# A change to a kernel

A Trainium2 kernel in raw Bass. Each change is traced through the code before it is run; then its result is given, and at the end why.

## The inputs

From the reference program:

~~~python
D_MODEL = 1024
BATCH = 1
SEQ = 512
DEPTH = 1
N_MIXERS = 2
RMS_EPS = 1e-6
DN_HEAD_DIM = 128
DN_HEADS = D_MODEL // DN_HEAD_DIM
DN_WIDTH = DN_HEADS * DN_HEAD_DIM
DN_CONV = 4
DN_CHUNK = 64
DN_IN = 4 * DN_WIDTH + 2 * DN_HEADS
SWA_HEAD_DIM = 64
SWA_HEADS = D_MODEL // SWA_HEAD_DIM
SWA_KV_HEADS = SWA_HEADS // 8
SWA_GROUP = SWA_HEADS // SWA_KV_HEADS
SWA_QKV = (SWA_HEADS + 2 * SWA_KV_HEADS) * SWA_HEAD_DIM
WINDOW = 128
SWA_BLOCK = WINDOW
NUM_BUCKETS = 32
MAX_DISTANCE = 128
D_FF = 4 * D_MODEL
N_DN_LAYERS = (DEPTH + N_MIXERS - 1) // N_MIXERS
N_SWA_LAYERS = DEPTH // N_MIXERS
NSA_HEADS = 8
NSA_KV_GROUPS = 2
NSA_HPG = NSA_HEADS // NSA_KV_GROUPS
NSA_HEAD_DIM = 64
NSA_WIDTH = NSA_HEADS * NSA_HEAD_DIM
NSA_KV_WIDTH = NSA_KV_GROUPS * NSA_HEAD_DIM
CMP_BLOCK = 32
CMP_STRIDE = 16
CMP_HIDDEN = 128
SLC_BLOCK = 64
SLC_TOPK = 16
WINDOW_2 = 512
N_BRANCH = 3
FORCED_SCORE = 1.0e4
MLA_HEADS = 8
MLA_NOPE_DIM = 64
MLA_ROPE_DIM = 32
MLA_V_DIM = 64
Q_BLOCK = 128
def setup_inputs(seed=0):
    out = dict(first_inputs(seed))
    for name, value in second_inputs(seed + 1).items():
        if name != "x":
            out[name + "_2"] = value
    return out
def setup_inputs(seed=0):
    import zlib
    import numpy as np
    out = dict(_drawn_inputs(seed))
    spreads = {}
    factors = {'norm_mix': 2.87,
     'norm_mlp': 3.322,
     'norm_final': 3.005,
     'dn_norm_w': 4.762,
     'ada_b_2': 8.0,
     'norm_g_2': 8.0,
     'cmp_pos_2': 8.0,
     'cmp_k_w1_2': 7.184,
     'cmp_k_w2_2': 6.742,
     'q_norm_g_2': 8.0,
     'w_q_up_2': 3.256,
     'kv_norm_g_2': 8.0,
     'final_norm_g_2': 2.818}
    for name, (base, spread) in spreads.items():
        noise = np.random.default_rng([zlib.crc32(name.encode()), seed]).standard_normal(out[name].shape)
        drawn = base * np.exp(spread * noise) if base else spread * noise
        out[name] = __import__('jax').numpy.asarray(drawn.astype(out[name].dtype))
    for name, factor in factors.items():
        out[name] = (out[name] * factor).astype(out[name].dtype)
    return out
~~~

## The kernel

This version passes the check below. Parts that the changes do not touch are left out, as marked.

~~~python
import itertools
from contextlib import ExitStack
import numpy as np
import concourse.bass as bass
from concourse import mybir
P = 128
D = 1024
T = 512
KT = D // P
CH = T // P
H = 8
FF = 4 * D
# ... lines 13 to 41 left out
N_NSA, N_STEPS = 64, 96
# ... lines 43 to 51 left out
def step_fill(i):
    if i < 2:
        return 6, 0
    return 4, 1 if Z_FIRST <= i < N_NSA and i % 4 else 2
def unit_hooks():
    hooks, made = {}, 0
    for i in range(Z_LAST):
        made += sum(step_fill(i))
# ... lines 60 to 68 left out
JOBS = {"rot ks": ("dve", "sin ks"), "turn vs": ("dve", "post vs"), "rot q0": ("dve", "sin q0"),
# ... lines 70 to 74 left out
        "block scores 1": ("dve", "scaled 1"), "latent sums": ("dve", "latent base"), "block turned 0": ("act", "ev block 0"),
        "block turned 1": ("act", "ev block 1"), "latent root 0": ("dve", "cq 1"), "latent root 1": ("dve", "ckv"),
# ... lines 77 to 142 left out
def build(nc, A, out, const_cols, const2_cols):
# ... lines 144 to 146 left out
    with ctx:
# ... lines 148 to 325 left out
        for name in """ident_in const_in nm_in nm_tr nm_col ones_set ba_hi eps_set x_sq x_rms x_inv x_dg xtr xev rs_ps x_f h_hi h_lo vec_in vec_tr vec_col out_done w_hi w_lo w_used n_sq n_acc
# ... lines 327 to 334 left out
            e_sq e_add at_s at_mask at_max at_neg at_exp at_scale at_t at_tev at_lo at_o at_inv at_coef at_part at_done
# ... lines 336 to 342 left out
        STEPS = {
            "pe": ["mlp sums", "mlp across", "modulation", "positions turned", "square sums 2", "root 2 across",
                "rot ks", "turn vs", "rot q0", "turn gate", "rot kr", "rot kw", "turn vw", "square sums 1",
                "root 1 across", "rot q1", "swap k", "hidden k", "swap v", "hidden v", "rot q2", "second layer",
                "rotate kc", "rot q3", "block scores 0", "block scores 1", "latent sums", "block turned 0",
                "block turned 1", "latent root 0", "latent root 1", "block values 0", "block values 1",
# ... lines 349 to 370 left out
            "dve": ["mlp mean", "mlp inv", "mlp h 0", "mlp h 1", "mlp low 0", "mlp h 2", "mlp h 3", "mlp low 2",
# ... lines 372 to 376 left out
                "post kw", "post vw", "x base", "x normed 0", "x normed 1", "x normed 2", "sin q1", "post q1",
# ... lines 378 to 380 left out
                "sum inv", "coef", "probs", "latent base q", "latent base", "z 0", "cq 0", "cq 1", "ckv",
# ... lines 382 to 414 left out
        def after(eng, who, name):
            eng.wait_ge(s[who + "_steps"], step_count(who, name))
# ... lines 417 to 436 left out
        def step_key(i):
            if i < N_NSA:
                return "nsa", i // 16, i // 4 % 2, i // 8 % 2, i % 4
            return "mla", (i - N_NSA) // 4, None, None, i % 4
# ... lines 441 to 449 left out
        def combined(p):
            return (p + 1) // 4 if p < N_NSA // 2 else N_NSA // 8 + p - N_NSA // 2 + 1
# ... lines 452 to 496 left out
        def _(sp):
# ... lines 498 to 523 left out
            def decay_rows(use):
                if 2 <= use < H:
                    sp.wait_ge(s["clamped"], use - 1)
                elif use in (H, H + 1):
                    sp.wait_ge(s["clamped"], use - 1)
                elif use > H + 1:
# ... lines 530 to 550 left out
            for n in range(5, DN_UNITS + KT):
                if n < 8:
                    pass
                elif n < DN_UNITS:
# ... lines 555 to 614 left out
            def load_two(name):
# ... lines 616 to 622 left out
                elif name == "gk":
                    sp.dma_start(stage[:, slot, :, 0:MN], w_in2_T[:, :, AT_GATE:AT_GATE + MN]).then_inc(w_in[slot], 16)
                    sp.dma_start(stage[:, slot, :, MN:MD], w_in2_T[:, :, AT_KR:AT_KR + MR]).then_inc(w_in[slot], 16)
                elif name in ("oC", "oD"):
                    sp.dma_start(stage[:, slot, :, :].rearrange("p m c -> p (m c)"), w_out2_T[:, KH + 2 + (name == "oD"), :])\
                        .then_inc(w_in[slot], 16)
                elif name[0] == "o":
# ... lines 630 to 639 left out
            for name in UNITS2:
# ... lines 641 to 654 left out
                if name == "z6":
                    after(sp, "pe", "block turned 1")
# ... lines 657 to 672 left out
        def _(act):
# ... lines 674 to 801 left out
            def o_first(h, c):
# ... lines 803 to 805 left out
                elif h:
# ... lines 807 to 935 left out
            for m in range(KT):
                if m < KT - RING:
                    next_hi(U_MLP + (QUARTERS - 1) * 16 + KT + m, (U_MLP + m) % RING)
                elif m < KT - 1:
# ... lines 940 to 953 left out
            def taken(name):
# ... lines 955 to 959 left out
                elif name[0] == "c":
# ... lines 961 to 1019 left out
                kind, e, b, g, qt = step_key(i)
                keys, coef = (qt + 1) * P, ainv[:, i % 4:i % 4 + 1]
                act.wait_ge(s["at_inv"], i + 1)
                if kind == "nsa":
                    at = (g * 4 + e) * 3 + 1 + b
                    if i == 0:
                        after(act, "dve", "gates")
                    coef = acoef[:, i % 4:i % 4 + 1]
                    act.activation(coef, ainv[:, i % 4:i % 4 + 1], ACT.Copy, scale=gate2[:, qt, at:at + 1]).then_inc(s["at_coef"], 1)
                    act.wait_ge(s["at_coef"], i + 1)
                act.activation(prob[:, i % 2, 0:keys], prob[:, i % 2, 0:keys], ACT.Copy, scale=coef).then_inc(s["at_scale"], 1)
            def turned(i):
                act.wait_ge(s["at_t"], i + 1)
                if i >= 4:
                    act.wait_ge(s["at_o"], i // 2 - 1)
                act.activation(turned_tile(0, i), ps[:, 4, 0:(i % 4 + 1) * P], ACT.Copy).then_inc(s["at_tev"], 1)
            def block_tanh(w):
                name = f"hidden {'kv'[w]}"
                after(act, "pe", name)
                done(act.activation(hid[:, w, 0], aux_bank(name)[:, 0:2 * NCP].rearrange("p (g n) -> p g n", g=2),
                                    ACT.Tanh, scale=0.5), f"tanh {'kv'[w]}")
            def mix_high(k):
                after(act, "dve", f"mixed {k}")
                if k == 0:
                    act.wait_ge(s["w_used"], N2["z7"] + 1)
                done(act.activation(hhi[:, k], gated[:, k % 2], ACT.Copy), f"mix high {k}")
            def jobs(i):
                if i == 0:
                    value_high(1, "vw")
                if i == 2:
                    after(act, "pe", "root 1 across")
                    done(act.activation(rr1[:, :], aux_bank("root 1 across"), ACT.Copy), "ev root 1")
                if i in (12, 16):
                    block_tanh((12, 16).index(i))
                if i == 32:
                    after(act, "dve", "less max")
                    done(act.activation(csc[:, :, :], csc[:, :, :], ACT.Exp), "block exp")
                if i == 28:
                    after(act, "act", "ev cq1")
                    for w in range(2):
                        done(act.activation(csq[w][:, :], cn[:, w], ACT.Square), f"square cq{w}")
                if i == 32:
                    after(act, "act", "ev ckv")
                    done(act.activation(csq[2][:, :], cn[:, 2], ACT.Square), "square ckv")
                if i in (37, 38):
                    g = i - 37
                    after(act, "pe", f"block turned {g}")
                    done(act.activation(cpT[:, g], aux_bank(f"block turned {g}"), ACT.Copy), f"ev block {g}")
                if i in VALUE_STEP:
                    n = VALUE_STEP.index(i)
                    after(act, "pe", f"latent values {n}")
                    if n == 2:
                        after(act, "pool", "cos up 0")
                    if n == 4:
                        after(act, "dve", "mixed 3")
                    done(act.activation(v_mla[n // 4][:, n % 4, :, 0:DK], aux_bank(f"latent values {n}")[:, 0:4 * DK].rearrange("p (h d) -> p h d", h=4),
                                        ACT.Copy), f"latent values {n}")
                if i in ROPE_STEP:
                    g = ROPE_STEP.index(i)
                    after(act, "pe", f"q rope {g}")
                    if g:
                        after(act, "dve", "z 7")
                    done(act.activation(qraw[g][:, :], aux_bank(f"q rope {g}"), ACT.Copy), f"ev q rope {g}")
                for j in range(QH // 2):
                    for what, dst in enumerate((qm, km)):
                        if i == PAIR_STEP[j] + what:
                            name = f"{'qk'[what]} up {j}"
                            after(act, "pe", name)
                            if what and j < 2:
                                after(act, "pool", "key rows")
                            else:
                                act.wait_ge(s["at_s"], 32 * (j + 1) if j < 2 else N_NSA + 8 * (j - 1))
                            for r in range(2):
                                ins = act.activation(dst[group(r), 2 * j % 4 + r], aux_bank(name)[group(r)], ACT.Copy)
                            done(ins, f"ev {name}")
                if i in (70, 71):
                    for k in ((i - 70) * 2, (i - 70) * 2 + 1):
                        mix_high(k)
                if i in (76, 84, 92):
                    mix_high(4 + (76, 84, 92).index(i))
# ... lines 1100 to 1111 stand in the diff
                done(act.activation(hhi[:, KT - 1, tokens(x)], mixed(KT - 1)[:, tokens(x)], ACT.Copy), f"mix high {KT - 1} {x}")
            def squares(e, x):
                after(act, "pe", f"back {e} {x}")
                for c in (2 * x, 2 * x + 1):
                    if e:
                        after(act, "act", f"squares {e - 1} {c}")
                    done(act.activation(squared[:, c], ps[:, BACK_BANKS[e][x], c % 2 * BACK:(c % 2 + 1) * BACK],
                                        ACT.Square, accum_out=row_sums[:, c, e:e + 1]), f"squares {e} {c}")
            def out_root(x):
                after(act, "dve", f"row sums {x}")
                after(act, "act", "root table")
                done(act.activation(row_mean[:, 1, 2 * x:2 * x + 2], row_mean[:, 0, 2 * x:2 * x + 2], ACT.Sqrt,
                                    scale=1.0 / D, bias=K["eps"][:, 0:1]), f"out root {x}")
            def rows_scaled(c):
                after(act, "dve", f"out inv {c // 2}")
                done(act.activation(y[:, c, 0:D - BACK], y[:, c, 0:D - BACK], ACT.Copy, scale=row_mean[:, 2, c:c + 1]), f"y {c}")
            last_high(0)
            done(act.activation(row_mean[:, 3, 0:1], K["eps"][:, 0:1], ACT.Sqrt), "root table")
            last_high(1)
            for e in range(4):
                squares(e, 0)
            out_root(0)
            squares(0, 1)
            rows_scaled(0)
            squares(1, 1)
            rows_scaled(1)
            squares(2, 1)
            squares(3, 1)
            out_root(1)
            rows_scaled(2)
        @block.gpsimd
        def _(pool):
            def split_lo(n, slot, cols=P, ks=KT):
                pool.wait_ge(s["ba_hi"], 1) if known(n, 0) else pool.wait_ge(s["w_hi"], n)
                pool.tensor_tensor(wlo[:, slot, 0:ks, 0:cols], stage[:, slot, 0:ks, 0:cols], whi[:, slot, 0:ks, 0:cols],
                                   ALU.subtract).then_inc(s["w_lo"], 1)
            pool.memset(epsc[:, :], EPS).then_inc(s["eps_set"], 1)
            pool.memset(ones0[:, :], 1.0).then_inc(s["ones_set"], 1)
            for t in (lev32, lev64, inv, turned32, turned64):
                pool.memset(t[:, :, :], 0.0).then_inc(s["zeroed"], 1)
            pool.memset(invT[:, :, :, :], 0.0).then_inc(s["zeroed"], 1)
            pool.memset(blocks[:, :, :], 0.0).then_inc(s["zeroed"], 1)
            pool.memset(half_power[:, :], -0.5).then_inc(s["zeroed"], 1)
            pool.wait_ge(s["zeroed"], 8)
            pool.memset(blocks[:, :, :].rearrange("p r j -> p (r j)")[:, 0:BLK * BLK:BLK + 1], 1.0).then_inc(s["zeroed"], 1)
            pool.wait_ge(w_in[0], 16)
            pool.tensor_copy(whi[:, 0, :, 0:BA_N], stage[:, 0, :, 0:BA_N]).then_inc(s["ba_hi"], 1)
            split_lo(0, 0, BA_N)
            split_lo(1, 1)
            for n in range(2, 4):
                split_lo(n, n)
            def next_split(name):
                n = UNIT[name] + RING
                split_lo(n, n % RING)
            def clamp(h):
                pool.wait_ge(gcr_in[h % 2], h // 2 * 16 + 16)
                if h >= 2:
                    pool.wait_ge(s["low_ready"], h - 1)
                for c in range(CH):
                    ins = pool.tensor_scalar(dec[:, h % 2, c, :], gcrow[:, h % 2, c * P:(c + 1) * P], gcs[:, h, c:c + 1], 0.0,
                                             ALU.subtract, ALU.max)
                ins.then_inc(s["clamped"], 1)
            split_lo(RING, 0)
            for h in range(H):
                if h == 1:
                    clamp(0)
                if h:
                    clamp(h)
                next_split(f"k{h}")
            next_split("q0")
            next_split("v0")
            pool.wait_ge(s["k_norm"], 4 * H)
            pool.tensor_tensor(krs[:, :, :].rearrange("p h c -> p (h c)"), kss[:, :, :].rearrange("p h c -> p (h c)"),
                               half_power[:, :], ALU.pow).then_inc(s["k_root"], 1)
            for h in range(H - 2):
                next_split(f"z{h}")
            def out_low(h):
                pool.wait_ge(s["g_hi"], h + 1)
                pool.tensor_tensor(alo[0][:, h], gf[:, :], ahi[0][:, h], ALU.subtract).then_inc(s["g_lo"], 1)
            def out_power(h):
# ... lines 1192 to 1276 left out
            for i in range(N_STEPS):
                spine_units(i)
                if i == 1:
                    after(pool, "dve", "x base")
# ... lines 1281 to 1286 left out
                if i == 38:
                    after(pool, "dve", "latent base")
# ... lines 1289 to 1303 left out
        def _(dve):
# ... lines 1305 to 1667 left out
            for m in range(KT):
# ... lines 1669 to 1673 left out
                elif m < KT - 1:
# ... lines 1675 to 1702 left out
            after(dve, "pe", "positions turned")
# ... lines 1704 to 1811 left out
            def block_out(i, k):
                after(dve, "pe", f"block values {k}")
                dve.wait_ge(s["at_done"], combined((i - 5) // 2))
                done(dve.tensor_tensor(o_nsa[:, k, :], o_nsa[:, k, :], aux_bank(f"block values {k}"), ALU.add), f"block out {k}")
            def latent_base():
                after(dve, "pe", "latent sums")
                bank = aux_bank("latent sums")
                done(dve.tensor_scalar(lbase[:, 0:CH], bank[:, 0:CH], 4.0, EPS, ALU.mult, ALU.add), "latent base q")
                done(dve.tensor_scalar(lbase[:, CH:2 * CH], bank[:, CH:2 * CH], 8.0, EPS, ALU.mult, ALU.add), "latent base")
# ... lines 1821 to 1828 left out
            def mix(k):
                dve.wait_ge(s["at_done"], combined(N_NSA // 2 - 1 if k < 4 else N_NSA // 2 + 4 * (k - 3) - 1))
# ... lines 1831 to 1834 left out
            def out_sum(name):
# ... lines 1836 to 1840 left out
                elif name[1] != "A":
# ... lines 1842 to 1849 left out
            def most(i):
# ... lines 1851 to 1860 left out
                dve.tensor_scalar(aneg[:, c], amax[:, c], -(SCALE if i < N_NSA else SCALE_M), None, ALU.mult).then_inc(s["at_neg"], 1)
# ... lines 1862 to 1866 left out
            def turned_low(i):
                dve.wait_ge(s["at_tev"], i + 1)
                dve.tensor_tensor(turned_tile(1, i), ps[:, 4, 0:(i % 4 + 1) * P], turned_tile(0, i), ALU.subtract).then_inc(s["at_lo"], 1)
            def combine(p):
# ... lines 1871 to 1873 left out
                n, bank = combined(p), ps[:, 7, :] if kind == "nsa" else pair_cols(x)
# ... lines 1875 to 1883 left out
                dve.tensor_tensor(head_rows(p), head_rows(p), bank[DK:2 * DK], ALU.add).then_inc(s["at_done"], 1)
            def latent_low(n):
                after(dve, "act", f"latent values {n}")
                v = v_mla[n // 4][:, n % 4]
                done(dve.tensor_tensor(v[:, :, DK:2 * DK], aux_bank(f"latent values {n}")[:, 0:4 * DK].rearrange("p (h d) -> p h d", h=4),
                                       v[:, :, 0:DK], ALU.subtract), f"latent low {n}")
            def jobs(i):
                if i == 1:
                    value_low(1, "vw")
                if i - 1 in VALUE_STEP:
                    latent_low(VALUE_STEP.index(i - 1))
                if 3 <= i < 11:
                    k = i - 3
                    after(dve, "act", "ev root 1")
                    done(dve.scalar_tensor_tensor(out=xT[:, k], in0=xT[:, k], scalar=V["norm_final"][:, k:k + 1],
                                                  in1=rr1[:, :], op0=ALU.mult, op1=ALU.mult), f"x normed {k}")
                if i in (5, 17, 21):
                    q = (5, 17, 21).index(i) + 1
                    rotated(f"q{q}", q2T[:, q], ("kw", "q1", "q2")[q - 1])
                if i in (9, 10, 13, 14):
                    window((i - 9) // 4, (i - 9) % 4)
                if i in (12, 16):
                    hidden((12, 16).index(i))
                if i == 19:
                    block_keys()
                if i == 20:
                    block_keys_rotated()
                if i == 1:
                    after(dve, "pe", "square sums 1")
                    done(dve.tensor_scalar(xbase[:, 0:CH], ps[:, 4, 0:CH], 1.0, EPS, ALU.mult, ALU.add), "x base")
                if i in (27, 31):
                    block_scaled((27, 31).index(i))
                if i == 32:
                    block_less_max()
                if i == 37:
                    latent_base()
                if i == 33:
                    block_sums()
                if i == 34:
                    after(dve, "dve", "seen")
                    block_probs()
                if i in (41, 42, 43, 44):
                    block_out(i, i - 41)
                if i == 39:
                    after(dve, "pe", "latent root 0")
                    for w in range(2):
                        done(dve.scalar_tensor_tensor(out=cn[:, w], in0=cn[:, w], scalar=V["q_norm_g_2"][:, w:w + 1],
                                                      in1=aux_bank("latent root 0"), op0=ALU.mult, op1=ALU.mult), f"cq {w}")
                if i == 40:
                    after(dve, "pe", "latent root 1")
                    done(dve.scalar_tensor_tensor(out=cn[:, 2], in0=cn[:, 2], scalar=V["kv_norm_g_2"],
                                                  in1=aux_bank("latent root 1"), op0=ALU.mult, op1=ALU.mult), "ckv")
                if i in HOOKS and HOOKS[i][0] == "z":
                    z_silu(int(HOOKS[i][1]))
                if i - 2 in ROPE_STEP:
                    g = ROPE_STEP.index(i - 2)
                    after(dve, "pe", f"rot up {g}")
                    done(dve.tensor_tensor(rsin[:, :], aux_bank(f"rot up {g}"), table[:, 2], ALU.mult), f"sin up {g}")
                if i in (57, 58, 59, 65, 77, 78, 79, 82):
                    h = (57, 58, 59, 65, 77, 78, 79, 82).index(i)
                    after(dve, "dve", f"sin up {h // 4}")
                    after(dve, "pool", f"cos up {h // 4}")
                    dve.wait_ge(s["at_s"], 16 * (h + 1) if h < 4 else N_NSA + 4 * (h - 3))
                    r = group(1 - h % 2)
                    done(dve.tensor_tensor(qm[r, h % 4], rcos[r, :], rsin[r, :], ALU.add), f"q ready {h}")
                if i in (69, 70):
                    for k in range((i - 69) * 2, (i - 69) * 2 + 2):
                        mix(k)
                if i in (75, 83, 91):
                    mix(4 + (75, 83, 91).index(i))
            def last_mix(x):
                dve.wait_ge(s["at_done"], combined(N_STEPS // 2 - 2 + x))
                if x == 0:
                    after(dve, "pool", f"mix low {KT - 3}")
                done(dve.scalar_tensor_tensor(out=mixed(KT - 1)[:, tokens(x)], in0=out_tile(KT - 1)[:, tokens(x)], scalar=0.5,
                                              in1=zs2[:, KT - 1, tokens(x)], op0=ALU.mult, op1=ALU.mult), f"mixed {KT - 1} {x}")
            def last_low(x):
                after(dve, "act", f"mix high {KT - 1} {x}")
                done(dve.tensor_tensor(hlo[:, KT - 1, tokens(x)], mixed(KT - 1)[:, tokens(x)], hhi[:, KT - 1, tokens(x)], ALU.subtract),
                     f"mix low {KT - 1} {x}")
# ... lines 1964 to 1973 stand in the diff
                    out_sum(f"oB{i - A_FIRST - 17}")
                if 5 <= i and i % 2:
                    combine((i - 5) // 2)
                if i == N_STEPS:
                    for m in range(4):
                        last_sum("C", m)
                if i == N_STEPS + 1:
                    last_sum("C", 4)
                    last_sum("C", 5)
                    last_mix(0)
                    last_sum("C", 6)
                    last_sum("C", 7)
                    last_low(0)
                jobs(i)
            combine(N_STEPS // 2 - 1)
            def half_sum(m, x):
                after(dve, "pe", f"oD{m} {x}")
                after(dve, "dve", f"sum oC{m}")
                done(dve.scalar_tensor_tensor(out=xT[:, m, tokens(x)], in0=last_bank(m)[:, tokens(x)],
                                              scalar=mod[:, 2 * KT + m:2 * KT + m + 1], in1=xT[:, m, tokens(x)],
                                              op0=ALU.mult, op1=ALU.add), f"sum oD{m} {x}")
            def raw_rows(e, x):
                after(dve, "act", f"squares {e} {2 * x + 1}")
                dve.wait_ge(s["grow_in"], 16)
                done(dve.tensor_tensor(y[:, 2 * x:2 * x + 2, e * BACK:(e + 1) * BACK],
                                       ps[:, BACK_BANKS[e][x], :].rearrange("p (c f) -> p c f", c=2),
                                       bc_mid(grow[:, e * BACK:(e + 1) * BACK], 2), ALU.mult), f"raw {e} {x}")
            def row_sum(x):
                after(dve, "act", f"squares 3 {2 * x + 1}")
                done(dve.tensor_reduce(row_mean[:, 0, 2 * x:2 * x + 2], row_sums[:, 2 * x:2 * x + 2, :], AX.X, ALU.add), f"row sums {x}")
            def out_inverse(x):
                after(dve, "act", f"out root {x}")
                done(dve.reciprocal(row_mean[:, 2, 2 * x:2 * x + 2], row_mean[:, 1, 2 * x:2 * x + 2]), f"out inv {x}")
                after(dve, "dve", f"out inv {x}")
            def last_rows(c):
                done(dve.scalar_tensor_tensor(out=y[:, c, D - BACK:], in0=ps[:, BACK_BANKS[3][c // 2], c % 2 * BACK:(c % 2 + 1) * BACK],
                                              scalar=row_mean[:, 2, c:c + 1], in1=grow[:, D - BACK:], op0=ALU.mult, op1=ALU.mult),
                     f"y last {c}")
            half_sum(0, 0)
            half_sum(1, 0)
            last_mix(1)
            half_sum(2, 0)
            last_low(1)
            half_sum(3, 0)
            for m in range(4, KT):
                half_sum(m, 0)
                if m % 2 == 0:
                    raw_rows((m - 4) // 2, 0)
            half_sum(0, 1)
            raw_rows(2, 0)
            half_sum(1, 1)
            row_sum(0)
            half_sum(2, 1)
            half_sum(3, 1)
            out_inverse(0)
            last_rows(0)
            half_sum(4, 1)
            raw_rows(0, 1)
            half_sum(5, 1)
            last_rows(1)
            half_sum(6, 1)
            raw_rows(1, 1)
            half_sum(7, 1)
            raw_rows(2, 1)
            row_sum(1)
            out_inverse(1)
            last_rows(2)
            last_rows(3)
            done(dve.tensor_scalar(y[:, 3, 0:D - BACK], y[:, 3, 0:D - BACK], row_mean[:, 2, 3:4], None, ALU.mult), "y 3")
        @block.tensor
        def _(pe):
            def unit_parts(n, slot, hi, lo, width=P, ready=None, ks=range(KT), bank=None):
                pe.wait_ge(s["w_lo"], n + 1)
                bank = ps[0:width, slot % 2, :] if bank is None else bank
                todo = [(k, w, x) for k in ks for w, x in ((whi, hi), (wlo, hi), (whi, lo))]
                for i, (k, w, x) in enumerate(todo):
                    if ready is not None and i % 3 == 0:
                        ready(k)
                    mm = pe.matmul(bank, w[:, slot, k - ks[0], 0:width], x[:, k], start=(i == 0), stop=(i == len(todo) - 1))
                    if i == len(todo) - 1:
# ... lines 2054 to 2127 left out
            def consumed(n):
# ... lines 2129 to 2131 left out
                elif name[0] == "z":
# ... lines 2133 to 2193 left out
            def fill(n):
                some(stream, n)
                filled[0] += n
            def fill_to(n):
                fill(max(0, n - filled[0]))
# ... lines 2199 to 2263 left out
            def v_new(h, c):
# ... lines 2265 to 2270 left out
                elif c:
# ... lines 2272 to 2299 left out
            fill(24)
            level_32a(0)
            fill(6)
            level_32b(0)
            k_rows(0)
            fill(6)
            level_64a(0)
            fill(6)
            level_64b(0)
            fill(6)
# ... lines 2310 to 2313 left out
            for h in range(H):
# ... lines 2315 to 2317 left out
                fill(F_A)
# ... lines 2319 to 2321 left out
                fill(F_A)
# ... lines 2323 to 2326 left out
                fill(3 if ahead else F_A)
# ... lines 2328 to 2330 left out
                fill(3)
                o_first(h, 1)
                state_sum(h, 1)
                fill(F_A)
                o_rows(h, 1)
                state_read(h, 2)
                fill(F_A)
                v_new(h, 2)
                fill(3)
# ... lines 2340 to 2343 left out
                fill(F_A)
# ... lines 2345 to 2348 left out
                fill(3 if ahead else F_A)
# ... lines 2350 to 2352 left out
                fill(3)
                o_first(h, 3)
                o_rows(h, 3)
                fill(F_A)
                if ahead:
                    qk_products(g)
                    q_sums(g)
                    fill(F_A)
                    v_rows(g)
                    fill_to(48 * (g + 1))
            fill(15)
            out_turn(H - 1)
            fill(4 * 3 * (H - 1))
# ... lines 2366 to 2392 left out
            def up_units(q):
# ... lines 2394 to 2402 left out
                for m in range(first, KT):
                    if m < 2:
                        pe.wait_ge(s["res"], q * KT + KT - 1 + m)
                    elif not first or m > 2:
# ... lines 2407 to 2438 left out
            done(pe.transpose(ps[:, 4, P:P + CMP_HALF], cpos[0:CMP_HALF, :], ident[0:CMP_HALF, 0:CMP_HALF]),
                 "positions turned")
# ... lines 2441 to 2527 left out
            def block_turned(g):
                job = f"block turned {g}"
# ... lines 2530 to 2635 left out
                                   ready=(lambda k: after(pe, "pool", f"mix low {k}")) if m == 0 else None)
                for m in tiles:
                    after(pe, *UNIT_READER[UNITS2[UNITS2.index(f"oB{m}") - 2]])
                    yield from two(f"oB{m}", ks=range(KH, KH + 2),
                                   ready=(lambda k: after(pe, "pool", f"mix low {k}")) if m == 0 else None)
            def last_products(part, m):
                n, x = N2[f"o{part}"], KH + 2 + "CD".index(part)
                after(pe, "dve", f"sum o{part}{m - 2}" if m >= 2 else f"sum o{'BC'['CD'.index(part)]}{KT - 2 + m}")
                if m == 0:
                    pe.wait_ge(s["w_lo"], n + 1)
                    after(pe, "act", f"mix high {x}")
                for j, (w, h) in enumerate(((whi, hhi), (wlo, hhi), (whi, hlo))):
                    if m == 0 and j == 2:
                        after(pe, "pool" if part == "C" else "dve", f"mix low {x}")
                    mm = pe.matmul(last_bank(m), w[:, n % RING, m], h[:, x], start=(j == 0), stop=(j == 2))
                    if j == 2:
                        done(mm, f"o{part}{m}")
                    yield
            def last_fillers():
                for m in tiles:
                    yield from last_products("C", m)
            stream = itertools.chain(fillers(), out_fillers(), last_fillers())
            def fill(i, n):
                if i < Z_LAST or A_FIRST <= i:
                    some2(n)
            def jobs(i):
                if i == 0:
                    turn("vw")
                    square_sums_1()
                if i == 2:
                    job_free(pe, "root 1 across")
                    after(pe, "pool", "inv 1")
                    done(across(aux_bank("root 1 across"), nrec[:, CH:2 * CH]), "root 1 across")
                if i in (5, 17, 21):
                    rotate(f"q{(5, 17, 21).index(i) + 1}")
                if i in (9, 13):
                    swap((9, 13).index(i))
                if i in (12, 16):
                    hidden((12, 16).index(i))
                if i == 19:
                    second_layer()
                if i == 20:
                    rotate_kc()
                if 24 <= i < 32 and i % 2:
                    block_scores((i - 24) // 4, (i - 24) // 2)
                if 34 <= i < 38:
                    latent_sums(i - 34)
                if i in (37, 38):
                    block_turned(i - 37)
                if i in (39, 40):
                    latent_root(i - 39)
                if 41 <= i < 45:
                    block_values(i - 41)
                if i in VALUE_STEP:
                    latent_values(VALUE_STEP.index(i))
                if i in ROPE_STEP:
                    project_rope(ROPE_STEP.index(i))
                if i - 1 in ROPE_STEP:
                    project_rot(ROPE_STEP.index(i - 1))
                if i in PAIR_STEP:
                    project_q(PAIR_STEP.index(i))
                if i - 1 in PAIR_STEP:
                    project_k(PAIR_STEP.index(i - 1))
            def scores(i):
                kind, e, b, g, qt = step_key(i)
                if i >= 2:
                    pe.wait_ge(s["at_exp"], i - 1)
                bank = ps[:, 2 + i % 2, :]
                if kind == "nsa":
                    if qt == 0 and g == 0:
                        after(pe, "dve", f"post {('ks', 'kw')[b]}")
                        after(pe, "dve", f"post q{e}")
                    q, k = q2T[:, e, qt * P:(qt + 1) * P], kz[b][:, g, 0:(qt + 1) * P]
                else:
                    if qt == 0:
                        after(pe, "dve", f"q ready {e}")
                        after(pe, "act", f"ev k up {e // 2}")
                        pe.wait_ge(s["kr_in"], 64)
                    q, k = qm[:, e % 4, qt * P:(qt + 1) * P], km[:, e % 4, 0:(qt + 1) * P]
                pe.matmul(bank[:, 0:(qt + 1) * P], q, k, start=True, stop=True).then_inc(s["at_s"], 1)
# ... lines 2716 to 2721 stand in the diff
                    mm = pe.transpose(ps[:, 4, c * P:(c + 1) * P], prob[:, i % 2, c * P:(c + 1) * P], ident)
                mm.then_inc(s["at_t"], 1)
            def values(p):
                kind, e, b, g, x = pair_key(p)
                opens, shuts = kind == "mla" or (x, b) == (0, 0), kind == "mla" or (x, b) == (1, 1)
# ... lines 2727 to 2733 stand in the diff
                    after(pe, "dve", f"post {('vs', 'vw')[b]}")
                if p in (N_NSA // 2, N_NSA // 2 + 8):
                    after(pe, "dve", f"latent low {3 if p == N_NSA // 2 else 7}")
                for part in range(2):
                    t = turned_at(part, p)
                    both = t[:, 0:2 * n * P].rearrange("p (j c i) -> p j c i", j=2, c=n)
                    for c in range(n):
                        pe.matmul(bank.rearrange("p (j i) -> p j i", j=2), v_tile(p, c), both[:, :, c, :],
                                  start=opens and part == 0 and c == 0, stop=False)
                    mm = pe.matmul(bank[:, P:2 * P], v_tile(p, n), t[:, 2 * n * P:(2 * n + 1) * P], start=False, stop=shuts and part == 1)
                mm.then_inc(s["at_o"], 1)
# ... lines 2745 to 2756 stand in the diff
                    values(i // 2 - 2)
            def half_products(m, x):
                n, k = N2["oD"], KT - 1
                if x == 0:
                    after(pe, "dve", f"sum oD{m - 2} 0" if m >= 2 else f"sum oC{KT - 2 + m}")
                else:
                    after(pe, "dve", f"sum oD{m - 2} 1" if m >= 2 else f"sum oD{KT - 2 + m} 0")
                if m == 0:
                    pe.wait_ge(s["w_lo"], n + 1)
                    after(pe, "act", f"mix high {k} {x}")
                for j, (w, h) in enumerate(((whi, hhi), (wlo, hhi), (whi, hlo))):
                    if m == 0 and j == 2:
                        after(pe, "dve", f"mix low {k} {x}")
                    mm = pe.matmul(last_bank(m)[:, tokens(x)], w[:, n % RING, m], h[:, k, tokens(x)], start=(j == 0), stop=(j == 2))
                done(mm, f"oD{m} {x}")
            def back(m, x):
                after(pe, "dve", f"sum oD{m} {x}")
                e = m // 2
                if m == KT - 2:
                    after(pe, "dve", f"raw 0 {x}")
                for c in (2 * x, 2 * x + 1):
                    at = c % 2 * BACK + m % 2 * P
                    mm = pe.transpose(ps[:, BACK_BANKS[e][x], at:at + P], xT[:, m, c * P:(c + 1) * P], ident)
                if m % 2:
                    done(mm, f"back {e} {x}")
            half_products(0, 0)
            half_products(1, 0)
            for m in range(2, KT):
                half_products(m, 0)
                back(m - 2, 0)
            for m in tiles:
                half_products(m, 1)
                back(KT - 2 + m if m < 2 else m - 2, int(m >= 2))
            back(KT - 2, 1)
            back(KT - 1, 1)
_INS = ["x", "norm_mix", "norm_mlp", "norm_final", "dn_w_in", "dn_conv_w", "dn_a_log", "dn_dt_bias", "dn_norm_w",
        "dn_w_out", "mlp_w_up", "mlp_w_down", "c_2", "positions_2", "ada_w_2", "ada_b_2", "norm_g_2", "w_in_2",
        "cmp_pos_2", "cmp_k_w1_2", "cmp_k_w2_2", "cmp_v_w1_2", "cmp_v_w2_2", "q_norm_g_2", "w_q_up_2",
        "kv_norm_g_2", "w_kv_up_2", "w_out_2", "final_norm_g_2"]
def kernel(**inputs):
    import concourse.bacc as bacc
    from concourse.bass_utils import run_bass_kernel_spmd
    nc = bacc.Bacc("TRN2", target_bir_lowering=False, num_devices=1)
    arrays, A = {}, {}
    def give(name, a):
        arrays[name] = a
        A[name] = nc.dram_tensor(name, a.shape, mybir.dt.from_np(a.dtype), kind="ExternalInput").ap()
    for name in _INS:
        give(name, np.ascontiguousarray(inputs[name]))
    consts, cols = shape_constants()
    give("consts", consts)
    consts2, cols2 = shape_constants_2()
    give("consts2", consts2)
    out = nc.dram_tensor("out", (T, D), mybir.dt.float32, kind="ExternalOutput").ap()
    build(nc, A, out, cols, cols2)
    r = run_bass_kernel_spmd(nc, [arrays], core_ids=[0])
    return r.results[0]["out"].reshape(1, T, D)
~~~

## The check

Each version is built for the chip and then run in the instruction-level simulator with its race detector on. The run must end, and the outputs must be finite and agree with the reference within bounds. A version can fail by a data race, a semaphore race, a deadlock, NaN or inf, wrong values, a read of memory that it has not written, or a refusal by the build. The simulator fills memory that was never written with NaN and refuses most reads of bytes that still belong to an earlier tile.

## Change 1, to the kernel above

~~~diff
--- before.py
+++ after.py
@@ -1100,12 +1100,12 @@
             for i in range(N_STEPS + 2):
                 if i < N_STEPS:
                     spine_units(i)
+                if i >= 2:
+                    turned(i - 2)
                 if 1 <= i <= N_STEPS:
                     scaled(i - 1)
                 if i < N_STEPS:
                     soft(i)
-                if i >= 2:
-                    turned(i - 2)
                 jobs(i)
             def last_high(x):
                 after(act, "dve", f"mixed {KT - 1} {x}")
@@ -1964,10 +1964,10 @@
             for i in range(N_STEPS + 3):
                 if 1 <= i <= N_STEPS:
                     weigh(i - 1)
-                if i >= 3:
-                    turned_low(i - 3)
                 if i < N_STEPS:
                     most(i)
+                if 2 <= i < N_STEPS + 2:
+                    turned_low(i - 2)
                 if A_FIRST < i <= A_FIRST + 16 and (i - A_FIRST) % 2 == 0:
                     out_sum(f"oA{(i - A_FIRST) // 2 - 1}")
                 if A_FIRST + 17 <= i <= A_FIRST + 24:
@@ -2716,6 +2716,8 @@
             def turned(i):
                 qt = i % 4
                 pe.wait_ge(s["at_scale"], i + 1)
+                if i == 0:
+                    after(pe, "dve", "x base")
                 if i:
                     pe.wait_ge(s["at_lo"], i)
                 for c in range(qt + 1):
@@ -2727,7 +2729,7 @@
                 n, bank = 2 * x + 1, pair_cols(x)
                 pe.wait_ge(s["at_lo"], 2 * p + 2)
                 if kind == "mla":
-                    pe.wait_ge(s["at_done"], combined(max(p - 2, N_NSA // 2 - 1)))
+                    pe.wait_ge(s["at_done"], combined(p - 1))
                 elif p >= 4 and p % 4 == 0:
                     pe.wait_ge(s["at_done"], combined(p - 1))
                 if kind == "nsa" and x == 0 and g == 0 and e == 0:
@@ -2745,12 +2747,13 @@
             for i in range(N_STEPS + 3):
                 if i < N_STEPS:
                     scores(i)
-                    fill(i, step_fill(i)[0])
-                    jobs(i)
                 elif i < N_STEPS + 2:
                     fill(i, 6)
                 if 2 <= i < N_STEPS + 2:
                     turned(i - 2)
+                if i < N_STEPS:
+                    fill(i, step_fill(i)[0])
+                    jobs(i)
                 if 2 <= i < N_STEPS + 2:
                     fill(i, step_fill(i)[1] if i < N_STEPS else 6)
                 if i >= 4 and i % 2 == 0:
~~~

### Trace

1. Hunks.
   - ACT loop: `turned(i - 2)` moves ahead of `scaled(i - 1)` and `soft(i)`. It touches bank 4, the `turned_tile(0, ·)` slots, `at_t`, `at_o` and `at_tev`.
   - DVE loop: `turned_low` moves one trip earlier, to `i - 2`, and after `most(i)`. It touches bank 4, `turned_tile(1, ·)` and `at_lo`.
   - PE `turned`: a wait on step "x base" is added for i == 0.
   - PE `values`: the mla wait becomes `combined(p - 1)` on `at_done`.
   - PE loop: the first fill and `jobs(i)` go behind `turned(i - 2)`.

2. Can the new ACT order close a cycle? For trip i=2, ACT `turned(0)` waits at_t>=1. PE gives it in its trip 2 after at_scale>=1, which `scaled(0)` raised in ACT trip 1. For trip 50, PE `turned(48)` needs at_scale>=49 (ACT trip 49) and at_lo>=48, from `turned_low(47)` in DVE trip 49. ACT `turned(48)` also needs at_o>=23, from `values(22)` in PE trip 48. All sources are earlier trips, and PE waits for nothing in ACT trip 50. No cycle arises here.

3. DVE trip 50 runs `weigh(49)`, `most(50)`, `turned_low(48)`. `most(50)` needs scores(50), which PE issues before `turned(48)`; scores(50) waits at_exp>=49, from ACT trip 48. `turned_low(48)` waits at_tev>=49, which ACT now posts before `soft(50)`. It does not depend on later DVE work.

4. Does the early transpose overwrite bank 4 while `ps[:, 4, 0:CH]` is still unread? `square_sums_1()` runs in PE jobs(0), and DVE reads it in jobs(1), after `weigh(0)`. The count at_scale>=1 proves only `weigh(0)`. Formerly jobs(2), which waits for pool "inv 1", came first. The added `after(pe, "dve", "x base")` replaces that order. "x base" is in the DVE list, and DVE trip 1 depends on no printed PE trip-2 work, so the wait is reachable and bank 4 is clean.

5. Bank 4 in steady state: PE `turned(i)` waits at_lo>=i, meaning DVE's read of i-1 has completed, and that read followed ACT's through at_tev. ACT and DVE reads of one bank are thus never concurrent, which matters because the Trainium skill's PSUM page counts read against read as a collision.

6. Turned slots: ACT `turned(4)` waits at_o>=1, so `values(0)` has finished. DVE's low write follows through at_tev>=5. For j=95 the wait is at_o>=46, from `values(45)` in PE trip 94. Moving DVE earlier loses nothing.

7. `prob[:, i % 2]`: `soft(i)` is left out, but ACT now waits at_t>=i-1 just before it, so PE has finished reading slot i-2. The in-place scale of i-1 uses the other slot.

8. Does `values(p)` still follow `combine(p - 1)`? It waits at_lo>=2p+2, raised by `turned_low(2p+1)`. That was DVE trip 2p+4, after `combine(p-1)` in trip 2p+3. Now it is trip 2p+3 itself, before that combine, so the implied order is gone. If the two `pair_cols` share a bank, a collision would follow. The mla wait closes it: p=33 requires combined(32)=9, and p=47 requires combined(46)=23. Trip 2p+3's combine needs only `values(p-1)` from PE trip 2p+2, so there is no cycle. For p=32, combined(31)=8.

9. For nsa, combined(p)=(p+1)//4, so reads of bank 7 finish once per four pairs. p=4 waits for 1 and p=28 for 7, by the unchanged elif. p=5..7 continue the open group, as `opens` shows. The body lines of `combine` are left out, but the counts fit.

10. The tail. PE 96 issues oC0 and oC1, then `turned(94)`, then oC2 and oC3. DVE 96 does `turned_low(94)` before `last_sum("C", 0)`, which oC2 needs; `turned_low(94)` needs only the transposes already issued. PE 97 issues oC4 and oC5 after sums 2 and 3, then `turned(95)` with at_lo>=95. DVE 97 does `turned_low(95)`, `combine(46)`, then sums 4 and 5, which oC6 and oC7 await. At PE 98, `values(47)` needs at_lo>=96 and combined(46): both exist. The guard `i < N_STEPS + 2` gives exactly 96 low turns.

11. PE jobs now follow transposes. ACT and DVE jobs(i) still wait by step name for jobs of trip i or earlier, and PE `turned(i-2)` needs only trip i-1 of both. ACT `spine_units` and several job bodies are left out; at_t now covers PE jobs one trip less, but printed consumers name their steps.

12. The riskiest access is `values(p)` writing `pair_cols(x)` beside `combine(p - 1)`, closed by `combined(p - 1)`; next is bank 4 at step 0, closed by "x base". No printed fault remains. The forecast is a pass, with slight doubt over unseen orderings in the job bodies.

Verdict before the run: it passes the check (chance of passing: 86 in 100).

### Result

The version deadlocked.

~~~text
DeadlockException: Deadlock detected!
simulate(): machine quiescent with 12 timeline(s) still parked — deadlock:
  Core 0: DVE waits for ACT, ACT waits for PE, PE waits for DVE.
  The program has branches, so an instruction said to be still to come may never run.
  Core 0: DVE is stuck at I-6724 (TensorTensor, kernel.py:1869): at_tev (Sem227) is 94 and must be >= 95. ACT I-3301 (Activation, kernel.py:1035) would add 1, but comes 1 instruction after I-3300, where ACT is stuck; 1 more instruction would add to it.
  Core 0: ACT is stuck at I-3300 (EventSemaphore, just before kernel.py:1035): at_t (Sem226) is 94 and must be >= 95. PE I-12574 (Matmult, kernel.py:2724) would add 1, but comes 6 instructions after I-12567, where PE is stuck; 1 more instruction would add to it.
  Core 0: PE is stuck at I-12567 (Matmult, kernel.py:2650): dve_steps (Sem215) is 145 and must be >= 146. DVE I-6727 (TensorScalarPtr, kernel.py:1843) would add 1, but comes 2 instructions after I-6724, where DVE is stuck; 43 more instructions would add to it.
  Core 0: SP is stuck at I-738 (EventSemaphore, just before kernel.py:670): act_steps (Sem214) is 83 and must be >= 98. ACT I-3308 (Activati
~~~

## Trying a fix

DVE stands at line 1869, `turned_low(94)` in trip 96, needing `at_tev` 95. ACT stands in `turned(94)`, needing `at_t` 95. PE stands in a `last_products` matmul, needing `dve_steps` 146, ahead of its own `turned(94)`. The message says 43 DVE steps follow that one; the printed calls give 10 in trips 96 and 97 and 33 after the loop, so step 146 is "sum oB7", awaited by oC1. `out_sum` likely runs it in trip 96. The change put `turned_low(94)` before it, while PE's `elif` branch still fills oC0 and oC1 before `turned(94)`. The repair can let the transposes go first. Moving the tail fill behind them follows the order the change already gives every earlier trip; moving DVE's sums would alter many trips.

~~~diff
--- before.py
+++ after.py
@@ -2748,6 +2748,4 @@
                 if i < N_STEPS:
                     scores(i)
-                elif i < N_STEPS + 2:
-                    fill(i, 6)
                 if 2 <= i < N_STEPS + 2:
                     turned(i - 2)
@@ -2755,4 +2753,6 @@
                     fill(i, step_fill(i)[0])
                     jobs(i)
+                elif i < N_STEPS + 2:
+                    fill(i, 6)
                 if 2 <= i < N_STEPS + 2:
                     fill(i, step_fill(i)[1] if i < N_STEPS else 6)
~~~

PE trip 96 now issues `turned(94)` on counts from trip 95, so ACT and `turned_low(94)` proceed and "sum oB7" frees oC1. The total of 24 fill items stays. In trip 97, `turned(95)` needs only `turned_low(94)`; oC4 to oC7 then meet their sums in order. Explicit step waits still guard the product banks. The remaining risk is a race in left-out bodies that the deadlock hid, for the run stopped before the closing part. Chance of passing: 87 in 100.

The patched version passed the check.

The run confirms that the cycle is gone and that no further fault shows in this check; the version was not run on a chip. The patch cures the fault and keeps every part of the change, giving up only the place of six fill matmuls ahead of the transposes in each of trips 96 and 97. The forecast says that in trip 97 `turned(95)` "needs only `turned_low(94)`"; it also waits for `at_scale` 96.

## Why change 1 failed

The deciding rule comes from code and message: each queue stops at its unmet wait, so filler ahead of a producer must not wait for work behind that producer's consumer. The hang page of the Trainium skill lists unsatisfiable semaphore waits as a cause of hangs, so a chip would likely hang too. Before change 1, DVE's trip asked only for the low turn whose transposes PE had issued one trip earlier, and that offset protected the fill.

The trace in hindsight. Step 10 went wrong. It wrote "PE 96 issues oC0 and oC1, then `turned(94)`" without testing oC1's own wait, and called the transposes for `turned_low(94)` "already issued", although its own order put them behind that fill. For trip 96 it checked only that oC2 needs `last_sum("C", 0)`. Step 12 then wrote "No printed fault remains", which is false for the same reason. Step 3 tested the new DVE order at trip 50 alone, where nothing before `turned(48)` needs a later DVE sum.

The printed code points to the fault. oB costs 8 × 6 steps; the oA loop is left out, but one `out_sum` of oA every two trips fits 8 × 12, so 144 in all. At six per trip that is 24 trips from `A_FIRST`, so oC0 likely starts in PE trip `A_FIRST + 24`, the trip of `out_sum` for oB7. `A_FIRST` is not printed, and neither is line 1843, which the message names for step 146. If that trip is 96, which fits the message's count, oC1 closes the cycle. If it were 95, trip 96 would begin with oC2, which waits for `sum oC0`, also behind `turned_low(94)`. Step 1 should have noted that the `elif` fill kept its place; the patched version moves it behind the transposes.

To carry over. When a software-pipelined consumer moves one trip earlier, trace the drain trips apart from the steady state. Test every wait inside filler work that still precedes the producer against what now stands behind the moved consumer.
